# A change to a kernel

A Trainium2 kernel in raw Bass. Each change is traced through the code before it is run; then its result is given, and at the end why.

## The inputs

From the reference program:

~~~python
D_MODEL = 1024
BATCH = 1
SEQ = 512
DEPTH = 1
N_META = 16
GRID_W = 64
NA_WIN_ROWS = 8
NA_WIN_COLS = 16
NA_HEADS = 8
NA_HEAD_DIM = 64
NA_WIDTH = NA_HEADS * NA_HEAD_DIM
GLA_HEADS = 4
GLA_DK = 64
GLA_DV = 128
GLA_KW = GLA_HEADS * GLA_DK
GLA_VW = GLA_HEADS * GLA_DV
GLA_GATE_RANK = 16
GLA_GATE_TAU = 16.0
GLA_CHUNK = 64
MIX_WIDTH = NA_WIDTH + GLA_VW
IN_COLS = 3 * NA_WIDTH + 2 * GLA_KW + 2 * GLA_VW + 2 * GLA_GATE_RANK
D_FF = 2816
CONV_W = 3
RMS_EPS = 1e-6
N_HEADS = 8
HEAD_DIM = 64
ATTN_WIDTH = N_HEADS * HEAD_DIM
IDX_HEADS = 8
IDX_DIM = 64
TOPK_MAX = 256
Q_BLOCK = 128
CONV_CH = 512
CONV_WIDTH = 31
D_FF_2 = -(-8 * D_MODEL // (3 * 256)) * 256
N_MOD = 6
EPS = 1e-6
_drawn_inputs = setup_inputs
def setup_inputs(seed=0):
    out = dict(first_inputs(seed))
    for name, value in second_inputs(seed + 1).items():
        if name != "x":
            out[name + "_2"] = value
    return out
def setup_inputs(seed=0):
    import zlib
    import numpy as np
    out = dict(_drawn_inputs(seed))
    spreads = {}
    factors = {'ffn_conv_b': 3.201,
     'norm_mix_g_2': 8.0,
     'b_dw_2': 23.913,
     'conv_ln_g_2': 37.753,
     'conv_ln_b_2': 39.032,
     'norm_ffn_g_2': 8.0,
     'b_ada_2': 4.335,
     'norm_final_g_2': 7.697}
    for name, (base, spread) in spreads.items():
        noise = np.random.default_rng([zlib.crc32(name.encode()), seed]).standard_normal(out[name].shape)
        drawn = base * np.exp(spread * noise) if base else spread * noise
        out[name] = __import__('jax').numpy.asarray(drawn.astype(out[name].dtype))
    for name, factor in factors.items():
        out[name] = (out[name] * factor).astype(out[name].dtype)
    return out
~~~

## The kernel

This version passes the check below. Parts that the changes do not touch are left out, as marked.

~~~python
import numpy as np
import concourse.bass as bass
from concourse import mybir
from contextlib import ExitStack
F32 = mybir.dt.float32
F32R = mybir.dt.float32r
I32 = mybir.dt.int32
ALU = mybir.AluOpType
ACT = mybir.ActivationFunctionType
AX = mybir.AxisListType
P = 128
D = 1024
KD = D // P
SEQ = 512
META = 16
T = META + SEQ
EPS = 1e-6
GRID_W, GRID_R = 64, 8
# ... lines 19 to 31 left out
RING = 3
BLK = 8
ADA_RING = 4
# ... lines 35 to 48 left out
U0 = {}
_at = 0
for _n, _w in UNITS:
    U0[_n] = _at
    _at += _w
NUNIT = _at
T0 = {}
_at = 0
for _n, _w in UNITS:
    T0[_n] = _at
# ... lines 59 to 66 left out
def build(nc, wstream, ada, hT, vecs, consts, masks, scanm, bias, up, out):
    ctx = ExitStack()
    with ctx:
        def sb(name, shape, at, dt=F32):
            return nc.alloc_sbuf_tensor_at(name, shape, dt, offset=at)
# ... lines 72 to 79 left out
        uhi = sb("uhi", [P, KD, T], at, F32R); at += KD * T * 4
        ulo = sb("ulo", [P, KD, T], at, F32R); at += KD * T * 4
        raw = sb("raw", [P, RING, BLK * P], at); at += RING * BLK * P * 4
        whi = sb("whi", [P, RING, BLK * P], at, F32R); at += RING * BLK * P * 4
        wlo = sb("wlo", [P, RING, BLK * P], at, F32R); at += RING * BLK * P * 4
        vec = sb("vec", [P, NVEC], at); at += -(-4 * NVEC // 64) * 64
        ident = sb("ident", [P, P], at); at += 512
# ... lines 87 to 90 left out
        def arena(offset):
            return A0 + offset
# ... lines 93 to 101 left out
        rinv = small[:, 96:104]
        ssn = small[:, 104:105]
        rstdn = small[:, 105:106]
        top8 = small[:, 112:120]
        row_sum = small[:, 120:136].rearrange("p (b h) -> p b h", b=2)
        o = 0
# ... lines 108 to 113 stand in the diff
        KEND = o
        kend = sb("kend", [P, 4, T], arena(o)); o += 8448
        QDEC = o
        qdec = sb("qdec", [P, 4, T], arena(o)); o += 8448
        KINV = o
        kinv = sb("kinv", [P, 4, T], arena(o)); o += 8448
# ... lines 120 to 122 left out
        TX = o
# ... lines 124 to 136 left out
        S = sb("S", [P, 2, NCHUNK, 2, DV], U_AT + 10240)
# ... lines 138 to 143 left out
        vT = sb("vT", [P, 4, T], arena(TX))
# ... lines 145 to 171 left out
        q2 = sb("q2_", [P, 4, SEQ], arena(20992))
        k2 = sb("k2_", [P, 4, SEQ], arena(29184))
        qi2 = sb("qi2_", [P, 4, SEQ], arena(37376))
        ki2 = sb("ki2_", [P, SEQ], arena(45568))
        v2 = sb("v2_", [P, 4, 512], arena(47616))
# ... lines 177 to 179 left out
        wi2 = sb("wi2_", [P, 4, 8], arena(55808))
# ... lines 181 to 184 left out
        pt2 = sb("pt2", [P, 2, SEQ], arena(83072))
        otok2 = sb("otok2", [P, 512], arena(87168))
        sq4 = sb("sq4", [P, 2, T], arena(76928))
        ub4 = sb("ub4", [P, 2, T], arena(81152))
        rstd4 = sb("rstd4", [P, T], arena(85376))
        dtab = sb("dtab", [P, 896], arena(89216))
# ... lines 191 to 196 stand in the diff
        G = ctx.enter_context(nc.psum_tensor("G", [P, 2, 2, 512], F32))
        B4 = ctx.enter_context(nc.psum_tensor("B4", [P, 4, 512], F32))
        def norm_halves(W):
            return (1, W) if W <= 512 else (2, W // 2)
        ROWS4 = [(0, META + SEQ // 2), (META + SEQ // 2, SEQ // 2)]
# ... lines 202 to 209 left out
        def _(sp):
# ... lines 211 to 219 left out
            for n in range(RING):
                load_unit(n, n, None)
            sp.dma_start(ident[:, :], consts[:, 0:P]).then_inc(s["ident_in"], 16)
# ... lines 223 to 228 left out
            with sp.Fori(1, NUNIT // RING) as i:
                for r in range(RING):
                    load_unit(RING * i + r, r, RING * i + r - (RING - 1))
            for n in range(NUNIT // RING * RING, NUNIT):
                load_unit(n, n % RING, n - (RING - 1))
# ... lines 234 to 238 left out
        def _(pool):
            pool.memset(one_col[:, :], 1.0).then_inc(s["one_col"], 1)
            pool.wait_ge(s["one_col"], 1)
            def split_unit(n, i, arrived):
                pool.wait_ge(s[f"unit_in{i}"], arrived)
                pool.tensor_tensor(whi[:, i, :], raw[:, i, :], one_col[:, 0:1].broadcast_to([P, BLK * P]),
                                   ALU.mult).then_inc(s["unit_hi"], 1)
                pool.wait_ge(s["unit_hi"], n + 1)
                pool.tensor_tensor(wlo[:, i, :], raw[:, i, :], whi[:, i, :].bitcast(F32), ALU.subtract)\
                    .then_inc(s["unit_split"], 1)
            for n in range(RING):
                split_unit(n, n, 16)
            with pool.Fori(1, NUNIT // RING) as i:
                for r in range(RING):
                    pool.wait_ge(s["unit_used"], RING * i + r - (RING - 1))
                    split_unit(RING * i + r, r, 16 * i + 16)
            for n in range(NUNIT // RING * RING, NUNIT):
                pool.wait_ge(s["unit_used"], n - (RING - 1))
                split_unit(n, n % RING, 16 * (n // RING) + 16)
        @block.tensor
        def _(pe):
            def sums(norm):
                r, W = NORMS[norm]
                nh, hw = norm_halves(W)
                for k in range(KD):
                    pe.wait_ge(s["sq_done"], KD * r + k + 1)
                    for x in range(nh):
                        last = pe.matmul(B4[:, x, 0:hw], ones[:, :], scratch(norm)[0][:, k % 2, x * hw:(x + 1) * hw],
# ... lines 267 to 270 left out
            def unit_ready(n):
                pe.wait_ge(s["unit_split"], n + 1)
            def tile_free(t, at_least=2):
                pe.wait_ge(s["evac_done"], t - 1)
            def product(dst, slot, blocks, hi, lo, off, W, first=True, last=True, ready=None, halves=None):
                nh, hw = norm_halves(W)
                halves = halves or [(x * hw, hw) for x in range(nh)]
                for i, (b, k) in enumerate(blocks):
                    if ready:
                        ready(k)
                    for j, (w, u) in enumerate(((whi, hi), (whi, lo), (wlo, hi))):
                        for x, (x0, xw) in enumerate(halves):
                            ins = pe.matmul(dst[:, x, 0:xw], w[:, slot, b * P:(b + 1) * P],
                                            u[:, k, off + x0:off + x0 + xw],
                                            start=(first and i == 0 and j == 0),
                                            stop=(last and i == len(blocks) - 1 and j == 2))
                return ins
            def fm_tile(n, t, off=0, W=T, group=None, halves=None):
                unit_ready(n)
                if t >= 2:
                    tile_free(t)
# ... lines 292 to 306 stand in the diff
                for i in range(dict(UNITS)[name]):
                    fm_tile(U0[name] + i, T0[name] + i, group="mix_pre" if name == "z" else None)
            pe.wait_ge(s["up_in"], 16)
            pe.wait_ge(s["evac_done"], T0["z"] + 1)
            def gate_logits(j):
                if j >= 2:
                    pe.wait_ge(s["gate_x"], j - 1)
                for x in range(2):
                    last = pe.matmul(B4[:, 2 * (j % 2) + x, 0:T // 2], upt[:, j * P:(j + 1) * P],
                                     zT[:, x * (T // 2):(x + 1) * (T // 2)], start=True, stop=True)
# ... lines 317 to 353 stand in the diff
                    bank = 2 * (i % 2) + d
                    if i >= 2:
                        pe.wait_ge(s["state_done"], 4 * (i - 1))
                    else:
                        pe.wait_ge(s["by_token_done"], 10)
                    for hh in range(GLA_H):
                        hp, par = hh // 2, hh % 2
                        last = pe.matmul(B4[par * DK:(par + 1) * DK, bank, hp * DV:(hp + 1) * DV],
                                         kendT[p0:p0 + n, tile, (2 * d + hp) * P + par * DK:(2 * d + hp) * P + (par + 1) * DK],
                                         vgl[p0:p0 + n, tile, hh * DV:(hh + 1) * DV], start=True, stop=True)
                    last.then_inc(s["ds_ps"], 1)
            pe.wait_ge(s["state_done"], 4 * (NCHUNK - 1))
            for i in range(5):
                n, t0 = (P, META + P * i) if i < 4 else (META, 0)
                if i >= 2:
                    pe.wait_ge(s["amat_done"], i - 1)
                for par in range(2):
                    bank = 2 * (i % 2) + par
                    for d in range(2):
                        for hp in range(2):
                            last = pe.matmul(B4[0:n, bank, (2 * d + hp) * P:(2 * d + hp) * P + n],
                                             kinv[par * DK:(par + 1) * DK, 2 * d + hp, t0:t0 + n],
                                             qdec[par * DK:(par + 1) * DK, 2 * d + hp, t0:t0 + n],
# ... lines 377 to 381 left out
                if i == 0:
                    pe.wait_ge(s["evac_done"], T0["g_gl"] + 4)
                chunks = (2 * i + 1, 2 * i + 2) if i < 4 else (0,)
                for par in range(2):
                    for hp in range(2):
                        hh = 2 * hp + par
                        pe.matmul(G[:, i % 2, par, hp * P:hp * P + n], vgl[0:n, i, hh * DV:(hh + 1) * DV],
                                  Amat[0:n, i % 2, (2 * par + hp) * P:(2 * par + hp) * P + n],
                                  start=True, stop=False)
                        for x, c in enumerate(chunks):
# ... lines 392 to 408 left out
            def na_scores(st):
# ... lines 410 to 413 left out
                for par in range(2):
                    bank = 2 * (st % 2) + par
# ... lines 416 to 483 left out
            for i in range(8):
                fm_tile(U0["w_o"] + i, T0["w_o"] + i, FT0, FT, group="mix" if i == 0 else None)
            sums("mix_post")
            sums("ffn_pre")
            def ffn_pair(name, p, x, group=None, W=FT):
                for half in range(2):
                    n = U0[name] + 2 * p + half
                    t = T0[name] + 2 * p + half
                    pe.wait_ge(s["unit_split"], n + 1)
                    pe.wait_ge(s["evac_done"], t - 1)
                    product(G[:, (T0[name] + half) % 2], (U0[name] + 2 * x + half) % RING, [(k, k) for k in range(KD)],
                            uhi, ulo, 0, W,
                            ready=(lambda k: split_ready(group, k)) if group and half == 0 else None)\
                        .then_inc(s["unit_used"], 1)
# ... lines 498 to 503 left out
            def ffn_out(name):
                pe.wait_ge(s["ylow_done"], JF * (1 if name == "ffn_out" else 2))
                with pe.Fori(0, KD // 2) as i:
                    for r in range(2):
                        for x in range(3):
                            pe.wait_ge(s["unit_split"], 6 * i + (U0[name] + 3 * r + x + 1))
                            if x == 0:
                                pe.wait_ge(s["evac_done"], 2 * i + (T0[name] + r - 1))
                            ks = range(BLK * x, min(BLK * (x + 1), JF))
                            product(G[:, (T0[name] + r) % 2], (U0[name] + 3 * r + x) % RING,
                                    [(k - BLK * x, k) for k in ks], yhi, ylo, 0, SEQ, first=(x == 0), last=(x == 2))\
                                .then_inc(s["unit_used"], 1)
# ... lines 516 to 520 left out
            for m in range(NMOD * KD):
                last = pe.matmul(B4[:, 3, m:m + 1], ada_acc[:, m * P:(m + 1) * P], ones[:, 0:1], start=True, stop=True)
            last.then_inc(s["mod_ps"], 1)
            sums("mix2")
            for i in range(8):
                fm_tile(U0["u2"] + i, T0["u2"] + i, 0, SEQ, group="mix2" if i == 0 else None)
# ... lines 527 to 566 stand in the diff
                par = hh % 2
                if q >= 2:
                    pe.wait_ge(s["s2_read"], q - 1)
                elif q == 0:
                    pe.wait_ge(s["ln_read"], 1)
                    pe.wait_ge(s["lnv_read"], 1)
                pe.matmul(B4[:, q % 2, 0:P * (b + 1)], q2[par * 64:(par + 1) * 64, hh // 2, P * b:P * (b + 1)],
                          k2[par * 64:(par + 1) * 64, hh // 2, 0:P * (b + 1)], start=True, stop=True)\
                    .then_inc(s["s2_ps"], 1)
            def transposes2(q):
# ... lines 577 to 580 left out
                for c in range(b + 1):
                    last = pe.transpose(G[:, q % 2, 1, c * P:(c + 1) * P], S2[:, q % 3, c * P:(c + 1) * P], ident[:, :])
                last.then_inc(s["t2_ps"], 1)
            def values2(q):
# ... lines 585 to 588 left out
                for c in range(b + 1):
                    last = pe.matmul(B4[:, 2 + b % 2, hh * 64:(hh + 1) * 64], pt2[:, q % 2, c * P:(c + 1) * P],
                                     v2[:, c, hh * 64:(hh + 1) * 64], start=(c == 0), stop=(c == b))
                last.then_inc(s["o2_ps"], 1)
            def turn2(b):
                pe.wait_ge(s["otok2_done"], b + 1)
                for f in range(4):
                    last = pe.transpose(B4[:, 2 + b % 2, f * P:(f + 1) * P], otok2[:, f * P:(f + 1) * P], ident[:, :])
                last.then_inc(s["turned2"], 1)
            for q in range(37):
                if q < 32:
                    scores2(q)
                    if q % 4 == 1:
                        gate_tile("gb2", q // 4)
# ... lines 603 to 608 left out
            for i in range(8):
                n, hi, lo = U0["proj2"] + i, (ah, ch)[i % 2], (al, cl)[i % 2]
                unit_ready(n)
                if i == 0:
                    pe.wait_ge(s["al_done"], 16)
                    pe.wait_ge(s["evac_done"], T0["proj2"])
                if i == 1:
                    pe.wait_ge(s["cl_done"], 4)
                for ct in range(2):
                    t = T0["proj2"] + 2 * i + ct
                    pe.wait_ge(s["evac_done"], t - 3)
                    last = product(G[:, t % 2, (t // 2) % 2:(t // 2) % 2 + 1], n % RING, [(4 * ct + k, k) for k in range(4)],
                                   hi, lo, 0, SEQ)
                last.then_inc(s["unit_used"], 1)
            for i in range(8):
# ... lines 624 to 626 left out
                if i < 2:
                    pe.wait_ge(s["evac_done"], T0["out2"])
                product(G[:, t % 2], n % RING, [(k, k) for k in range(KD)], mh, ml, 0, SEQ,
                        ready=(lambda k: pe.wait_ge(s["ml_done"], k + 1)) if i == 0 else None)\
                    .then_inc(s["unit_used"], 1)
# ... lines 632 to 636 left out
        def _(act):
            def squares(norm, src, ready):
                r, W = NORMS[norm]
                for k in range(KD):
# ... lines 641 to 643 left out
                    act.activation(scratch(norm)[0][:, k % 2, 0:W], src(k), ACT.Square).then_inc(s["sq_done"], 1)
            def root(norm):
# ... lines 646 to 649 left out
                act.activation(rstd[:, 0:W].rearrange("p (x w) -> p x w", x=nh), B4[:, 0:nh, 0:hw], ACT.Ln,
                               bias=v("eps"), scale=1.0 / D).then_inc(s["ln_done"], 1)
                act.wait_ge(s["ln_done"], r + 1)
                act.activation(rstd[:, 0:W], rstd[:, 0:W], ACT.Exp, scale=-0.5).then_inc(s["rstd_done"], 1)
            def high(group, norm, off, shift=None):
                W = NORMS[norm][1]
                for k in range(KD):
                    act.wait_ge(s["u_done"], KD * {"mix_pre": 0, "ffn_pre": 1, "mix2": 2, "ffn2": 3}[norm] + k + 1)
                    if shift is None:
                        ins = act.activation(uhi[:, k, off:off + W], scratch(norm)[1][:, k % 2, 0:W], ACT.Copy)
                    else:
                        ins = act.activation(uhi[:, k, off:off + W], scratch(norm)[1][:, k % 2, 0:W], ACT.Identity,
                                             bias=shift(k))
                    ins.then_inc(s["uhi_done"], 1)
            def tile_ready(n):
                act.wait_ge(s["unit_used"], n + 1)
            def evac(name, i, dst, func=ACT.Copy, rows=P, W=T, **kw):
                n, t = U0[name] + i, T0[name] + i
                nh, hw = norm_halves(W)
                tile_ready(n)
                act.activation(dst.rearrange("p (x w) -> p x w", x=nh), G[0:rows, t % 2, 0:nh, 0:hw], func, **kw)\
                    .then_inc(s["evac_done"], 1)
# ... lines 672 to 678 left out
            evac("z", 0, zT[:, :], rows=32)
            for i in range(2):
                evac("q_gl", i, qgl[:, i, :])
            for i in range(2):
                evac("k_gl", i, kgl[:, i, :])
            def gate(j):
                b = j % 2
                act.wait_ge(s["gate_x"], j + 1)
                act.activation(te[:, b, :], tx[:, b, :], ACT.Abs).then_inc(s["act_step"], 1)
                act.wait_ge(s["act_step"], 2 * j + 1)
                act.activation(te[:, b, :], te[:, b, :], ACT.Exp, scale=-1.0).then_inc(s["act_step"], 1)
# ... lines 690 to 692 left out
                act.activation(te[:, b, :], kend[:, j, :], ACT.Exp, scale=1.0 / 16).then_inc(s["gate_eb"], 1)
                ends = (META - 1, META + CHUNK - 1) if j < 2 else (0, META)
                act.activation(dec[:, j, 0:1], kend[:, j, ends[0]:ends[0] + 1], ACT.Exp, scale=1.0 / 16)
                act.activation(dec[:, j, 1:NCHUNK], kend[:, j, ends[1]:ends[1] + CHUNK * (NCHUNK - 2) + 1:CHUNK], ACT.Exp,
                               scale=1.0 / 16)
                act.wait_ge(s["gate_used"], 2 * j + 1)
# ... lines 699 to 714 stand in the diff
                to = dst[:, META:T].rearrange("p (c r) -> p r c", r=GRID_R)
                act.activation(dst[:, 0:META], G[:, t % 2, 0, 0:META], ACT.Copy)
# ... lines 717 to 729 stand in the diff
                n = P if i < 4 else META
                act.wait_ge(s["by_token_ps"], i + 1)
                act.activation(vna[0:n, i, :], B4[0:n, i % 4, :], ACT.Copy).then_inc(s["by_token_done"], 1)
            for i in range(5):
                n = P if i < 4 else META
                act.wait_ge(s["by_token_ps"], i + 6)
                if i == 0:
                    act.wait_ge(s["unit_used"], U0["g_gl"] + 4)
                act.activation(kendT[0:n, i, :], B4[0:n, (i + 5) % 4, :], ACT.Copy).then_inc(s["by_token_done"], 1)
            for i in range(5):
                n, t0 = (P, META + P * i) if i < 4 else (META, 0)
                act.wait_ge(s["ogl_ps"], i + 1)
                for par in range(2):
                    ins = act.activation(oT[:, par:4:2, t0:t0 + n],
                                         G[:, i % 2, par, 0:2 * P].rearrange("p (a n) -> p a n", a=2)[:, :, 0:n], ACT.Copy)
                ins.then_inc(s["ogl_done"], 1)
            act.wait_ge(s["ogl_done"], 5)
            for hh in range(GLA_H + 1):
# ... lines 748 to 751 left out
                if hh >= 1:
# ... lines 753 to 756 left out
                    act.activation(grs[:, g % 2, :].rearrange("p (x w) -> p x w", x=2), G[:, g % 2, :, 0:T // 2], ACT.Ln,
                                   bias=v("eps"), scale=1.0 / DV).then_inc(s["gln_done"], 1)
                    act.wait_ge(s["gln_done"], g + 1)
                    act.activation(grs[:, g % 2, :], grs[:, g % 2, :], ACT.Exp, scale=-0.5).then_inc(s["grs_done"], 1)
# ... lines 761 to 771 left out
            def na_turned(a, n=P):
                act.wait_ge(s["na_turned"], a + 1)
                for f in range(4):
                    if a < 4:
                        dst = onaT[:, f, META:T].rearrange("p (r c) -> p c r", r=GRID_R)[:, 16 * a:16 * a + 16, :]
                        src = G[:, 1, a % 2, f * P:(f + 1) * P].rearrange("p (c r) -> p c r", r=GRID_R)
                    else:
                        dst, src = onaT[:, f, 0:META], G[:, 1, 0, f * P:f * P + n]
                    ins = act.activation(dst, src, ACT.Copy, scale=v("na_gain", f))
                ins.then_inc(s["na_evac"], 1)
            def na_root(a, n=P):
# ... lines 783 to 785 left out
                act.activation(rstdn[0:n], ssn[0:n], ACT.Ln, bias=vec[0:n, VCOL["eps"]:VCOL["eps"] + 1],
                               scale=1.0 / 512).then_inc(s["na_ln"], 1)
                act.wait_ge(s["na_ln"], a + 1)
                act.activation(rstdn[0:n], rstdn[0:n], ACT.Exp, scale=-0.5).then_inc(s["na_rstd"], 1)
            def na_pt_evac(st):
# ... lines 791 to 795 left out
                act.activation(pt[0:META, st % 2, 0, 384:512], G[0:META, 0, 0, 384:512], ACT.Copy).then_inc(s["na_pt0"], 1)
# ... lines 797 to 808 left out
            act.activation(pt[0:META, 0, 0, 0:P], B4[0:META, 2, 0:P], ACT.Copy).then_inc(s["meta_pt"], 1)
            na_root(4, META)
            na_turned(4, META)
            for k in range(KD):
                if k < 4:
                    src = onaT[:, k, :]
                else:
                    act.wait_ge(s["ogl_out"], k - 3)
                    src = oT[:, k - 4, :]
                if k == 0:
                    act.wait_ge(s["na_evac"], 5)
                act.activation(uhi[:, k, :], src, ACT.Copy).then_inc(s["uhi_done"], 1)
# ... lines 821 to 823 left out
            squares("mix_post", lambda k: m1[:, k, :], lambda k: act.wait_ge(s["evac_done"], T0["w_o"] + k + 1))
# ... lines 825 to 828 left out
            def ffn_evac(name, p, x, half, dst, func=ACT.Copy, W=FT):
                act.wait_ge(s["unit_used"], U0[name] + 2 * p + (half + 1))
                nh, hw = norm_halves(W)
                act.activation(dst.rearrange("p (x w) -> p x w", x=nh), G[:, (T0[name] + half) % 2, 0:nh, 0:hw], func)\
                    .then_inc(s["evac_done"], 1)
# ... lines 834 to 843 left out
            def ffn_high(p, x, before):
                act.wait_ge(s["yf_done"], p + (before + 1))
                act.wait_ge(s["yf_done"], 1)
                act.activation(yhi[:, bass.ds(p, 1), :].rearrange("p a n -> p (a n)"), yf[:, x, :], ACT.Copy)\
# ... lines 848 to 853 left out
            for c in range(KD):
# ... lines 855 to 859 left out
                act.wait_ge(s["unit_used"], U0["ffn_out"] + 3 * c + 3)
                act.activation(m2[:, c, :], G[:, t % 2, 0, :], ACT.Copy).then_inc(s["evac_done"], 1)
            squares("ffn_post", lambda k: m2[:, k, :], lambda k: act.wait_ge(s["evac_done"], T0["ffn_out"] + k + 1))
            root("ffn_post")
            act.wait_ge(s["mod_ps"], 1)
            act.activation(mod, B4[:, 3, 0:NMOD * KD], ACT.Copy).then_inc(s["mod_done"], 1)
# ... lines 866 to 871 left out
            for j in range(4):
                evac("u2", 2 * j, z2[:, j, CONV_W - 1:CONV_W - 1 + SEQ], W=SEQ)
                if j >= 2:
                    act.wait_ge(s["z_done"], j - 1)
                evac("u2", 2 * j + 1, sgm[:, j % 2, :], ACT.Sigmoid, W=SEQ)
# ... lines 877 to 897 stand in the diff
                act.wait_ge(s["idx_ps"], e + 1)
                if e >= 2:
                    act.wait_ge(s["idx_acc"], e - 1)
# ... lines 901 to 913 stand in the diff
            act.activation(lnr[:, :], lnr[:, :], ACT.Exp, scale=-0.5).then_inc(s["lnr_done"], 1)
            for j in range(4):
                act.wait_ge(s["lnx_done"], j + 1)
                if j >= 2:
                    act.wait_ge(s["cl_done"], j - 1)
# ... lines 919 to 925 stand in the diff
            def exp2(q):
                b, hh = q // 8, q % 8
                act.wait_ge(s["nmx2"], q + 1)
                if hh == 0 and b >= 2:
                    act.wait_ge(s["rinv2"], b - 1)
                act.activation(S2[:, q % 3, 0:P * (b + 1)], S2[:, q % 3, 0:P * (b + 1)], ACT.Exp,
                               bias=nmx[:, q % 3:q % 3 + 1], accum_out=row_sum[:, b % 2, hh:hh + 1]).then_inc(s["p2_done"], 1)
            def pt2_evac(q):
# ... lines 934 to 937 left out
                act.activation(pt2[:, q % 2, 0:P * (b + 1)], G[:, q % 2, 1, 0:P * (b + 1)], ACT.Copy)\
                    .then_inc(s["pt2_done"], 1)
            for q in range(37):
                if q < 32 and q % 4 == 1:
# ... lines 942 to 944 left out
                    evac("gb2", i, sgb[i // 4][:, i % 4, :], W=SEQ)
# ... lines 946 to 949 left out
                if q >= 12 and q % 8 == 4:
                    b = q // 8 - 1
                    act.wait_ge(s["turned2"], b + 1)
                    for f in range(4):
                        act.activation(ah[:, f, P * b:P * (b + 1)], B4[:, 2 + b % 2, f * P:(f + 1) * P], ACT.Copy)\
                            .then_inc(s["ah_done"], 1)
            act.wait_ge(s["evac_done"], T0["gb2"] + 8)
            for half in sgb:
                act.activation(half[:, :, :], half[:, :, :], ACT.Sigmoid).then_inc(s["sgb_done"], 1)
            for i in range(4):
                for br in range(2):
                    tile_ready(U0["proj2"] + 2 * i + br)
                    if i >= 1:
                        act.wait_ge(s["ml_done"], 2 * i)
                    for ct in range(2):
                        t = T0["proj2"] + 4 * i + 2 * br + ct
                        act.activation(yab[:, 2 * br + ct, :], G[:, t % 2, (t // 2) % 2, :], ACT.Copy)\
                            .then_inc(s["evac_done"], 1)
                for ct in range(2):
                    c = 2 * i + ct
                    act.wait_ge(s["mrg_done"], c + 1)
                    act.activation(mh[:, c, :], yab[:, ct, :], ACT.Copy).then_inc(s["mh_done"], 1)
            def residual_tiles(name, per, scale, before, rt):
                for c in range(KD):
                    t = T0[name] + c
                    act.wait_ge(s["unit_used"], U0[name] + per * (c + 1))
                    if c >= 2:
                        act.wait_ge(s["h_done"], before + c - 1)
                    act.activation(rt[:, c % 2, :], G[:, t % 2, 0, :], ACT.Copy, scale=scale(c)).then_inc(s["evac_done"], 1)
# ... lines 979 to 997 left out
        def _(dve):
            step = [0]
            def link(ins):
                step[0] += 1
                ins.then_inc(s["dve_step"], 1)
                dve.wait_ge(s["dve_step"], step[0])
            def normalise(norm, group, off, hoff, gain, shift=None):
# ... lines 1005 to 1008 left out
                for k in range(KD + 1):
# ... lines 1010 to 1014 left out
                    if k >= 1:
                        q = k - 1
                        dve.wait_ge(s["uhi_done"], base + q + 1)
                        if shift is None:
                            ins = dve.tensor_tensor(ulo[:, q, off:off + W], ub[:, q % 2, 0:W],
                                                    uhi[:, q, off:off + W].bitcast(F32), ALU.subtract)
                        else:
                            ins = dve.scalar_tensor_tensor(ulo[:, q, off:off + W], ub[:, q % 2, 0:W], shift(q),
                                                           uhi[:, q, off:off + W].bitcast(F32), ALU.add, ALU.subtract)
                        ins.then_inc(s["ulo_done"], 1)
# ... lines 1025 to 1036 left out
            for j in range(4):
                b, hp, fwd = j % 2, j % 2, j < 2
                dve.wait_ge(s["gate_ps"], j + 1)
                dve.tensor_scalar(tx[:, b, :].rearrange("p (x w) -> p x w", x=2), B4[:, 2 * b:2 * b + 2, 0:T // 2],
                                  v("gate_bias", j), None, ALU.add).then_inc(s["gate_x"], 1)
# ... lines 1042 to 1046 left out
                if j == 0:
                    dve.wait_ge(s["evac_done"], T0["k_gl"] + 2)
# ... lines 1049 to 1061 left out
                dve.tensor_tensor(kend[:, j, :], kgl[:, hp, :], tx[:, b, :], ALU.mult).then_inc(s["kend_done"], 1)
            dve.wait_ge(s["unit_used"], U0["g_gl"] + 4)
# ... lines 1064 to 1091 left out
            dve.wait_ge(s["evac_done"], T0["g_gl"] + 4)
# ... lines 1093 to 1099 left out
            def na_soft(st):
# ... lines 1101 to 1104 left out
                bank = 2 * (st % 2)
# ... lines 1106 to 1163 left out
            for k in range(KD):
                dve.wait_ge(s["uhi_done"], KD * SPLITS["mix"] + k + 1)
                src = onaT[:, k, :] if k < 4 else oT[:, k - 4, :]
                dve.tensor_tensor(ulo[:, k, :], src, uhi[:, k, :].bitcast(F32), ALU.subtract).then_inc(s["ulo_done"], 1)
# ... lines 1168 to 1171 left out
            def conv3(p, x, half, early):
                src, dst = ((av, tv), (ag, tg))[half]
                w = lambda k: vec[:, bass.ds(VCOL["cw"] + 44 * k + half + 2 * p, 1)]
                taps = [src[:, x, META - FT0 - 1 + k:META - FT0 - 1 + k + SEQ] for k in range(3)]
                dve.wait_ge(s["evac_done"], 2 * p + (T0["ffn_in"] + half + 1))
# ... lines 1177 to 1204 left out
            for m in range(NMOD * KD):
# ... lines 1206 to 1208 left out
                if k == 0:
                    ins = dve.tensor_scalar(acc, ada_in[:, m % ADA_RING, :], csilu[:, k:k + 1], None, ALU.mult)
                else:
                    dve.wait_ge(s["ada_used"], m - NMOD + 1)
                    ins = dve.scalar_tensor_tensor(acc, ada_in[:, m % ADA_RING, :], csilu[:, k:k + 1], acc,
                                                   ALU.mult, ALU.add)
                ins.then_inc(s["ada_used"], 1)
# ... lines 1216 to 1223 left out
            for j in range(4):
                dve.wait_ge(s["evac_done"], T0["u2"] + 2 * j + 2)
# ... lines 1226 to 1237 left out
            for j in range(4):
                k = CONV_W - 1
                dve.wait_ge(s["tap_done"], 4 * k + (j - 3))
                dve.scalar_tensor_tensor(cacc[:, j, :], z2[:, j, k:k + SEQ], v("w_dw", 4 * k + j), cacc[:, j, :],
                                         ALU.mult, ALU.add).then_inc(s["conv31_done"], 1)
# ... lines 1243 to 1249 stand in the diff
                    dve.wait_ge(s["relu_done"], e + 1)
                    r = sgm[:, e % 2, 0:P * (b + 1)]
                    w = wi2[:, b, j:j + 1]
                    if j == 0:
                        ins = dve.tensor_scalar(scx(b), r, w, None, ALU.mult)
                    else:
                        ins = dve.scalar_tensor_tensor(scx(b), r, w, scx(b), ALU.mult, ALU.add)
                    ins.then_inc(s["idx_acc"], 1)
# ... lines 1258 to 1260 left out
            for j in range(4):
                dve.scalar_tensor_tensor(cacc[:, j, :], B4[:, 0, :], -1.0 / CONV_CH, cacc[:, j, :], ALU.mult, ALU.add)\
# ... lines 1263 to 1285 left out
            def soft2(q):
# ... lines 1287 to 1294 left out
                dve.scalar_tensor_tensor(x, B4[:, q % 2, 0:W], 64 ** -0.5, x, ALU.mult, ALU.add).then_inc(s["s2_read"], 1)
# ... lines 1296 to 1320 left out
            for i in range(4):
                dve.wait_ge(s["evac_done"], T0["proj2"] + 4 * (i + 1))
# ... lines 1323 to 1333 left out
            def add_residual(name, rt):
                for c in range(KD):
                    dve.wait_ge(s["evac_done"], T0[name] + c + 1)
# ... lines 1337 to 1339 left out
            def ffn2_dve(p, x):
                dve.wait_ge(s["evac_done"], 2 * p + (T0["ffn_in2"] + 2))
# ... lines 1342 to 1352 left out
def _columns(w, cols):
    cols = list(cols)
# ... lines 1355 to 1370 left out
def layout(x):
# ... lines 1372 to 1380 left out
    q2, k2, v2, qi, ki, wi, u2, ga, gb = np.cumsum([0, 512, 512, 512, 512, 64, 8, 1024, 1024])
# ... lines 1382 to 1406 left out
    ident = np.eye(P, dtype=np.float32)
# ... lines 1408 to 1410 left out
        lo, W = na_window(a)
# ... lines 1412 to 1446 left out
~~~

## The check

Each version is built for the chip and then run in the instruction-level simulator with its race detector on. The run must end, and the outputs must be finite and agree with the reference within bounds. A version can fail by a data race, a semaphore race, a deadlock, NaN or inf, wrong values, a read of memory that it has not written, or a refusal by the build. The simulator fills memory that was never written with NaN and refuses most reads of bytes that still belong to an earlier tile. The race detector takes semaphore waits and drains, with what follows from them, as order. Queue order serves between TensorE's matmuls and transposes, except in the row-tile case below; on another engine it does not order a compute instruction's write after an earlier compute instruction's read, whatever the distance. It also counts as data races, when nothing orders them, two engines on one PSUM bank and 32-partition quadrant, reads included; two matmuls from different row tiles of one tiling mode into one bank and quadrant; and two Pool instructions in which different Q7 cores both read or both write the same 16 partitions, the cores being counted from each operand's start partition. A wait on an engine's compute instruction covers its earlier compute instructions. Most reads of SBUF or PSUM bytes last written under another tensor's name are refused, padding included.

## Change 1, to the kernel above

~~~diff
--- before.py
+++ after.py
@@ -108,6 +108,7 @@
         qna = sb("qna", [P, 4, T], arena(o)); o += 8448
         kna = sb("kna", [P, 4, T], arena(o)); o += 8448
         vna = sb("vna", [P, 5, 512], arena(o)); o += 10240
+        vglT = sb("vglT", [P, 4, T], arena(o - 10240))
         vgl = sb("vgl", [P, 5, 512], arena(o)); o += 10240
         sg = sb("sg", [P, 4, T], arena(o)); o += 8448
         biasn = sb("biasn", [P, NA_H, 48 * 8], arena(o)); o += 12288
@@ -191,6 +192,8 @@
         caus = sb("caus", [P, P], arena(92800))
         ah = sb("ah", [P, 4, SEQ], arena(93312), F32R)
         al = sb("al", [P, 4, SEQ], arena(101504), F32R)
+        v2T = sb("v2T", [P, 4, SEQ], arena(93312))
+        wi2T = sb("wi2T", [8, SEQ], arena(101504))
         lnt = sb("lnt", [P, 2, SEQ], arena(109696))
         lnr = sb("lnr", [P, SEQ], arena(113792))
         res = sb("res", [P, KD, SEQ], U_AT)
@@ -292,15 +295,6 @@
                 product(G[:, t % 2], n % RING, [(k, k) for k in range(KD)], uhi, ulo, off, W,
                         ready=(lambda k: split_ready(group, k)) if group else None, halves=halves)\
                     .then_inc(s["unit_used"], 1)
-            def tm_tile(n, t, places, cols=P):
-                unit_ready(n)
-                tile_free(t)
-                for dst, tok in places:
-                    for k in range(KD):
-                        for j, (w, u) in enumerate(((whi, uhi), (whi, ulo), (wlo, uhi))):
-                            ins = pe.matmul(dst, tok(u, k), w[:, n % RING, k * P:k * P + cols],
-                                            start=(k == 0 and j == 0), stop=(k == KD - 1 and j == 2))
-                ins.then_inc(s["unit_used"], 1)
             pe.wait_ge(s["ones_in"], 16)
             sums("mix_pre")
             for name in ("z", "q_gl", "k_gl"):
@@ -317,37 +311,39 @@
                 last.then_inc(s["gate_ps"], 1)
             gate_logits(0)
             gate_logits(1)
-            def natural(t):
-                return [(G[:, t % 2, 0, i * P:(i + 1) * P],
-                         lambda u, k, i=i: u[:, k, META + i * P:META + (i + 1) * P]) for i in range(4)] \
-                    + [(G[0:META, t % 2, 1, 0:P], lambda u, k: u[:, k, 0:META])]
-            for i in range(4):
-                tm_tile(U0["v_gl"] + i, T0["v_gl"] + i, natural(T0["v_gl"] + i))
+            def by_token(sig, src, i, bank):
+                n, t0 = (P, META + P * i) if i < 4 else (META, 0)
+                for f in range(4):
+                    last = pe.transpose(B4[0:n, bank, f * P:(f + 1) * P], src[:, f, t0:t0 + n], ident[:, :])
+                last.then_inc(s[sig], 1)
+            for i in range(4):
+                fm_tile(U0["v_gl"] + i, T0["v_gl"] + i)
                 if i < 2:
                     gate_logits(i + 2)
-            for name in ("q_na", "k_na", "v_na"):
-                for i in range(4):
-                    fm_tile(U0[name] + i, T0[name] + i, halves=ROWS4)
+            for i in range(4):
+                fm_tile(U0["q_na"] + i, T0["q_na"] + i, halves=ROWS4)
+            pe.wait_ge(s["gate_x"], 4)
+            pe.wait_ge(s["ident_in"], 16)
+            for i in range(4):
+                fm_tile(U0["k_na"] + i, T0["k_na"] + i, halves=ROWS4)
+                by_token("vgl_ps", vglT, i, i)
+            for i in range(4):
+                fm_tile(U0["v_na"] + i, T0["v_na"] + i, halves=ROWS4)
+                if i == 0:
+                    pe.wait_ge(s["vgl_done"], 1)
+                    by_token("vgl_ps", vglT, 4, 0)
             for i in range(4):
                 fm_tile(U0["g_gl"] + i, T0["g_gl"] + i)
-            pe.wait_ge(s["ident_in"], 16)
             pe.wait_ge(s["evac_done"], T0["v_na"] + 4)
             for i in range(5):
-                n, t0 = (P, META + P * i) if i < 4 else (META, 0)
+                pe.wait_ge(s["vgl_done"], 5)
                 if i >= 4:
                     pe.wait_ge(s["by_token_done"], i - 3)
-                for f in range(4):
-                    last = pe.transpose(B4[0:n, i % 4, f * P:(f + 1) * P], vT[:, f, t0:t0 + n], ident[:, :])
-                last.then_inc(s["by_token_ps"], 1)
-            for j in range(4):
-                pe.wait_ge(s["kend_done"], j + 1)
+                by_token("by_token_ps", vT, i, i % 4)
+            pe.wait_ge(s["kend_done"], 4)
             for i in range(5):
-                n, t0 = (P, META + P * i) if i < 4 else (META, 0)
                 pe.wait_ge(s["by_token_done"], i + 2)
-                for j in range(4):
-                    last = pe.transpose(B4[0:n, (i + 5) % 4, j * P:(j + 1) * P], kend[:, j, t0:t0 + n], ident[:, :])
-                last.then_inc(s["by_token_ps"], 1)
-            pe.wait_ge(s["evac_done"], T0["v_gl"] + 4)
+                by_token("by_token_ps", kend, i, (i + 5) % 4)
             for i in range(NCHUNK - 1):
                 for d, c in ((0, i), (1, NCHUNK - 1 - i)):
                     tile, p0, n, _t = chunk_place(c)
@@ -527,40 +523,46 @@
             for i in range(4):
                 fm_tile(U0["qi2"] + i, T0["qi2"] + i, 0, SEQ)
             fm_tile(U0["ki2"], T0["ki2"], 0, SEQ)
-            def blocks(t, cols=P):
-                return [(G[:, t % 2, 0, i * P:i * P + cols], lambda u, k, i=i: u[:, k, i * P:(i + 1) * P])
-                        for i in range(4)]
-            tm_tile(U0["wi2"], T0["wi2"], blocks(T0["wi2"], 8), 8)
-            for name in ("q2", "k2"):
+            fm_tile(U0["wi2"], T0["wi2"], 0, SEQ)
+            for name in ("q2", "k2", "v2"):
                 for i in range(4):
                     fm_tile(U0[name] + i, T0[name] + i, 0, SEQ)
-            for i in range(4):
-                tm_tile(U0["v2"] + i, T0["v2"] + i, blocks(T0["v2"] + i))
+                    if name == "q2" and i == 1:
+                        for f in range(4):
+                            last = pe.transpose(B4[:, 0, 8 * f:8 * f + 8], wi2T[:, f * P:(f + 1) * P], ident[0:8, 0:8])
+                        last.then_inc(s["wi2_ps"], 1)
             def gate_tile(name, i):
                 fm_tile(U0[name] + i, T0[name] + i, 0, SEQ)
+            gate_tile("ga2", 0)
+            pe.wait_ge(s["wi2_done"], 1)
+            pe.wait_ge(s["evac_done"], T0["v2"] + 4)
+            for i in range(4):
+                for f in range(4):
+                    last = pe.transpose(B4[:, i, f * P:(f + 1) * P], v2T[:, f, i * P:(i + 1) * P], ident[:, :])
+                last.then_inc(s["v2_ps"], 1)
             for e in range(24):
                 b, j = 1 + e // 8, e % 8
                 par = j % 2
-                if e == 0:
-                    pe.wait_ge(s["evac_done"], T0["wi2"] + 1)
-                if e >= 4:
+                if e < 4:
+                    pe.wait_ge(s["v2_done"], e + 1)
+                else:
                     pe.wait_ge(s["relu_done"], e - 3)
                 pe.matmul(B4[:, e % 4, 0:P * (b + 1)], qi2[par * 64:(par + 1) * 64, j // 2, P * b:P * (b + 1)],
                           ki2[par * 64:(par + 1) * 64, 0:P * (b + 1)], start=True, stop=True)\
                     .then_inc(s["idx_ps"], 1)
                 if e % 6 == 5:
-                    gate_tile("ga2", e // 6)
+                    gate_tile("ga2", e // 6 + 1)
             pe.wait_ge(s["relu_done"], 24)
             for j in range(4):
                 pe.wait_ge(s["conv31_done"], j + 1)
                 last = pe.matmul(B4[:, 0, :], ones[:, :], cacc[:, j, :], start=(j == 0), stop=(j == 3))
             last.then_inc(s["ln_ps"], 1)
-            gate_tile("ga2", 4)
+            gate_tile("ga2", 5)
             for j in range(4):
                 pe.wait_ge(s["lnsq_done"], j + 1)
                 last = pe.matmul(B4[:, 1, :], ones[:, :], lnt[:, j % 2, :], start=(j == 0), stop=(j == 3))
                 last.then_inc(s["lnsq_used"], 1)
-            for i in range(5, 8):
+            for i in range(6, 8):
                 gate_tile("ga2", i)
             def scores2(q):
                 b, hh = q // 8, q % 8
@@ -699,16 +701,9 @@
                 act.activation(te[:, b, :], kend[:, j, :], ACT.Exp, scale=-1.0 / 16).then_inc(s["gate_eb"], 1)
                 act.wait_ge(s["gate_b"], 2 * j + 2)
                 act.activation(tx[:, b, :], tx[:, b, :], ACT.Exp, scale=1.0 / 16).then_inc(s["gate_ed"], 1)
-            def evac_tokens(name, i, dst):
-                t = T0[name] + i
-                tile_ready(U0[name] + i)
-                act.activation(dst[:, 0:4, i * P:(i + 1) * P],
-                               G[:, t % 2, 0, :].rearrange("p (a n) -> p a n", a=4), ACT.Copy)
-                act.activation(dst[0:META, 4, i * P:(i + 1) * P], G[0:META, t % 2, 1, 0:P], ACT.Copy)\
-                    .then_inc(s["evac_done"], 1)
             for i in range(4):
                 gate(i)
-                evac_tokens("v_gl", i, vgl)
+                evac("v_gl", i, vglT[:, i, :])
             def evac_columns(name, i, dst):
                 t = T0[name] + i
                 tile_ready(U0[name] + i)
@@ -717,13 +712,20 @@
                 act.activation(to[:, 0:4, :], G[:, t % 2, 0, META:META + 256].rearrange("p (r c) -> p r c", r=4), ACT.Copy)
                 act.activation(to[:, 4:8, :], G[:, t % 2, 1, 0:256].rearrange("p (r c) -> p r c", r=4), ACT.Copy)\
                     .then_inc(s["evac_done"], 1)
+            def vgl_evac(i):
+                n = P if i < 4 else META
+                act.wait_ge(s["vgl_ps"], i + 1)
+                act.activation(vgl[0:n, i, :], B4[0:n, i % 4, :], ACT.Copy).then_inc(s["vgl_done"], 1)
             for i in range(4):
                 evac_columns("q_na", i, qna[:, i, :])
             for i in range(4):
                 evac_columns("k_na", i, kna[:, i, :])
+                vgl_evac(i)
             act.wait_ge(s["kend_done"], 4)
             for i in range(4):
                 evac_columns("v_na", i, vT[:, i, :])
+                if i == 0:
+                    vgl_evac(4)
             for i in range(4):
                 evac("g_gl", i, sg[:, i, :], ACT.Silu)
             for i in range(5):
@@ -877,21 +879,23 @@
             for i in range(4):
                 evac("qi2", i, qi2[:, i, :], W=SEQ)
             evac("ki2", 0, ki2[:, :], W=SEQ)
-            t = T0["wi2"]
-            tile_ready(U0["wi2"])
-            act.activation(wi2[:, :, :], G[:, t % 2, 0, :].rearrange("p (a n) -> p a n", a=4)[:, :, 0:8], ACT.Copy,
-                           scale=8 ** -0.5).then_inc(s["evac_done"], 1)
+            evac("wi2", 0, wi2T[:, :], rows=8, W=SEQ)
             for i in range(4):
                 evac("q2", i, q2[:, i, :], W=SEQ)
+                if i == 1:
+                    act.wait_ge(s["wi2_ps"], 1)
+                    act.activation(wi2[:, :, :], B4[:, 0, 0:32].rearrange("p (a n) -> p a n", a=4), ACT.Copy,
+                                   scale=8 ** -0.5).then_inc(s["wi2_done"], 1)
             for i in range(4):
                 evac("k2", i, k2[:, i, :], W=SEQ)
             for i in range(4):
-                t = T0["v2"] + i
-                tile_ready(U0["v2"] + i)
-                act.activation(v2[:, :, i * P:(i + 1) * P], G[:, t % 2, 0, :].rearrange("p (a n) -> p a n", a=4), ACT.Copy)\
-                    .then_inc(s["evac_done"], 1)
+                evac("v2", i, v2T[:, i, :], W=SEQ)
             def gate_evac(i):
                 evac("ga2", i, sga[:, i, :], W=SEQ)
+            gate_evac(0)
+            for i in range(4):
+                act.wait_ge(s["v2_ps"], i + 1)
+                act.activation(v2[:, i, :], B4[:, i, :], ACT.Copy).then_inc(s["v2_done"], 1)
             act.wait_ge(s["z_done"], 4)
             for e in range(24):
                 b = 1 + e // 8
@@ -901,13 +905,13 @@
                 act.activation(sgm[:, e % 2, 0:P * (b + 1)], B4[:, e % 4, 0:P * (b + 1)], ACT.Relu, scale=64 ** -0.5)\
                     .then_inc(s["relu_done"], 1)
                 if e % 6 == 5:
-                    gate_evac(e // 6)
+                    gate_evac(e // 6 + 1)
             for j in range(4):
                 act.wait_ge(s["lnc_done"], j + 1)
                 if j >= 2:
                     act.wait_ge(s["lnsq_used"], j - 1)
                 act.activation(lnt[:, j % 2, :], cacc[:, j, :], ACT.Square).then_inc(s["lnsq_done"], 1)
-            gate_evac(4)
+            gate_evac(5)
             act.wait_ge(s["lnsq_used"], 4)
             act.activation(lnr[:, :], B4[:, 1, :], ACT.Ln, bias=v("eps"), scale=1.0 / CONV_CH).then_inc(s["lnv_read"], 1)
             act.wait_ge(s["lnv_read"], 1)
@@ -919,7 +923,7 @@
                 act.activation(lnt[:, j % 2, :], cacc[:, j, :], ACT.Silu, bias=v("ln_b", j)).then_inc(s["silu_done"], 1)
                 act.wait_ge(s["silu_done"], j + 1)
                 act.activation(ch[:, j, :], lnt[:, j % 2, :], ACT.Copy).then_inc(s["ch_done"], 1)
-            for i in range(5, 8):
+            for i in range(6, 8):
                 gate_evac(i)
             act.wait_ge(s["evac_done"], T0["ga2"] + 8)
             act.activation(sga[:, :, :], sga[:, :, :], ACT.Sigmoid).then_inc(s["sga_done"], 1)
@@ -1243,7 +1247,7 @@
             def scx(b):
                 first = (0, 0, 256, 640)[b]
                 return scb[:, first:first + P * (b + 1)]
-            dve.wait_ge(s["evac_done"], T0["wi2"] + 1)
+            dve.wait_ge(s["wi2_done"], 1)
             e = 0
             for b in range(1, 4):
                 for j in range(8):
~~~

### Trace

1. Hunks in order.
- `vglT` [P,4,T] is placed at `arena(o - 10240)`, which is `vna`'s start.
- `v2T` is placed on `ah`, and `wi2T` [8,SEQ] on `al`.
- `tm_tile` is removed.
- PE, first part: v_gl becomes `fm_tile`. `by_token` transposes fill B4 banks under `vgl_ps`. The `evac_done` v_gl wait goes, and the `ident_in` wait moves up.
- PE, second part: wi2 and v2 become `fm_tile` plus transposes into B4 (`wi2_ps`, `v2_ps`). ga2 tile 0 moves ahead of the index loop and the later ga2 numbers shift by one.
- ACT: `evac` into the T buffers, then copies out of B4 (`vgl_done`, `wi2_done`, `v2_done`). Gate evacuations are renumbered.
- DVE: the wait becomes `wi2_done` 1.

2. Weight orientation. Does `product` use the same unit layout? `tm_tile` read `w[:, n % RING, k*P:k*P+cols]` as moving with K on partitions; `fm_tile` reads the same block as stationary. The result is features on partitions and tokens on columns. For wi2 the stationary takes all 128 columns where 8 were used. `split_unit` multiplies all `BLK * P` columns, so those bytes are written, and `rows=8` keeps only output rows 0 to 7. The contents of the other columns cannot reach a kept row.

3. v_gl tiles. W=528 gives two halves of 264, in `G[:, t%2, 0]` and `[.., 1]`, one bank each with its own start. `evac("v_gl", i, vglT[:, i, :])` reads `G[0:128, t%2, 0:2, 0:264]`, in matching shape. `tile_free(t)` still covers the evacuation of tile t-2.

4. Are all four feature rows of `vglT` ready at the first transpose? With i=0, `fm_tile` for k_na 0 has t = T0["k_na"] and waits for `evac_done` >= t-1 = T0["v_gl"]+7. That exceeds T0["v_gl"]+4, so every v_gl evacuation is complete.

5. Bank reuse in B4, first part. Gate logits use banks 0-1 (even j) and 2-3 (odd j), read by the DVE `tensor_scalar` that increments `gate_x`. `pe.wait_ge(s["gate_x"], 4)` precedes any transpose, so DVE has finished with all four.
- `vgl_ps` i=0..3 fills banks 0..3.
- i=4 fills bank 0 after `vgl_done` 1, the evacuation of bank 0.
- `by_token_ps` i=0..3 reuses banks 0..3 after `vgl_done` 5; i=4 takes bank 0 after `by_token_done` 1.
- kend i=0 takes bank 1 after `by_token_done` 2, i=3 takes bank 0 after 5, and i=4 takes bank 1 after 6.
Each wait names the previous reader of that bank, so the PSUM page's bank × quadrant collision, which also catches reads against writes, has no opening.

6. Does this part hang? ACT runs gate(0), v_gl 0 up to gate(3), v_gl 3. gate(2) needs `gate_x` 3, hence gate_logits(2), issued after v_gl 0, which needs only the k_gl 0 evacuation. gate_logits(3) follows v_gl 1, which needs k_gl 1. `gate_x` 4 on PE comes after q_na 3, and ACT reaches q_na only after gate(3). ACT then alternates k_na i with `vgl_evac(i)`, while PE issues fm k_na i then by_token i. k_na 2 needs the k_na 0 evacuation, which ACT does before `vgl_evac(0)`. On v_na 0, PE waits for `vgl_done` 1 and posts `vgl_ps` 5; ACT waits for that after evacuating v_na 0. ACT's preceding `kend_done` 4 wait rests on DVE's gate loop, which the printed lines tie to earlier gate work. The progress is acyclic.

7. Overlay of `vglT` and `vna`. The first ACT write of `vna` waits for `by_token_ps` 1, a PE instruction behind all five vglT transposes, so the old reads are over. `vna` is rewritten as [0:128, 0..3] and [0:16, 4], under its own name. `vglT` reaches byte 8448, 256 bytes into `vna` slot 4; partitions 16 and up there keep vglT bytes. The printed writes cover only 16 rows for that tile, as before the change, so a read of the rest would already have met unwritten bytes. The NA reads are left out.

8. `vgl` contents. Old: `dst[:, 0:4, i*P:...]`, token tile then feature. New: `vgl[0:n, i, :]` from `B4[0:n, i%4, f*P + feature]`, the same map, with META rows in tile 4. The state matmul's removed `evac_done` wait is replaced by `vgl_done` 5, met earlier on PE.

9. wi2. At q2 i=1, `fm_tile` waits for `evac_done` >= T0["q2"], which equals T0["wi2"]+1, so `wi2T` is written exactly in time. The transpose takes [8,128] with `ident[0:8, 0:8]`, giving [128,8] at `B4[:, 0, 8f:8f+8]`; K=8 matches on both operands. All 32 columns are written before ACT reads `[0:32]`, and wi2[p,f,h] is the weight of token 128f+p with scale 8 ** -0.5 kept. Bank 0's earlier reader, the mix2 root, precedes u2 through the split chain. The four transposes share one row tile. DVE then waits for `wi2_done`.

10. v2. After `evac_done` T0["v2"]+4 and `wi2_done` 1, PE fills banks 0..3. Bank 3's earlier reader, ACT's `mod` copy, is behind those ACT increments. Index products e=0..3 wait for `v2_done` e+1, the reader of bank e; e=4 onward wait for `relu_done` e-3. The dropped T0["wi2"]+1 wait is implied by the larger one, which covers qi2 and ki2 too. Different row tiles (par 0 and 64) go to banks of different parity.

11. Gate renumbering. PE: 0 early; e=5, 11, 17, 23 give 1, 2, 3, 4; then 5; then 6, 7. ACT prints the same order. ga2 2 at e=11 needs the evacuation of ga2 0, done before the loop. PE issues ga2 0 before the v2 transposes and ACT evacuates it before waiting for `v2_ps`, so neither blocks the other.

12. Could early writes hit live bytes? `v2T` spans 93312 to 101504 and `wi2T` starts at 101504. Printed neighbours are `caus`, ending at 93312, and `lnt` at 109696. `ah` is first written at q=12, after ACT's `v2_ps` waits; `al` follows `ah`. `sga[:, 0, :]` is now written before `z_done` 4. The address of `sga` is left out, but it must coexist with `z2`, `cacc` and `sgm`, all still used at its old first write at e=5, so those cannot be under it.

13. The six new semaphore names have no declaration in the diff, and the code that makes `s` is left out. No printed line shows a fixed list, so no fault rests on it.

14. Weighing: no printed line gives an unordered pair, a cycle or a foreign-name read. The riskiest new access is ACT's `vna` write over `vglT`, closed by `act.wait_ge(s["by_token_ps"], i + 1)` behind the vglT transposes on PE. Next comes reuse of the B4 gate banks, closed by `gate_x` 4. The forecast is that this version passes.

Verdict before the run: it passes the check (chance of passing: 88 in 100).

### Result

The version passed the check.

## Why change 1 passed

A near version failed with a data race:

~~~text
RaceCondition: Single-core race (core 0)
READ(v2T_141) without proper synchronization with prior op WRITE(v2T_141) which is Activation instruction #484, but this READ is only synchronized with Activation instructions through #483.
Prior Instruction I-7284 : ACT Activation wait:S[unit_used]>=127 out=[dt.float32@v2T_141_set+1536:[[2048, 128], [1, 512]]] in=[dt.float32@G_set:[[2048, 128], [1, 512]], 0, 1, 0] func=ActivationFunctionType.Copy  update:S[evac_done]++1
[cut]
~~~

From that version to this one:

~~~diff
--- before.py
+++ after.py
@@ -536,4 +536,5 @@
             gate_tile("ga2", 0)
             pe.wait_ge(s["wi2_done"], 1)
+            pe.wait_ge(s["evac_done"], T0["v2"] + 4)
             for i in range(4):
                 for f in range(4):
~~~

The place closest to breaking is the first read of `v2T` by the transposes. `gate_tile("ga2", 0)` comes just before and calls `fm_tile`, whose `tile_free(t)` waits only for `s["evac_done"], t - 1`. With ga2 tile 0 following v2's four tiles, as ACT evacuates them, t - 1 is T0["v2"] + 3: three v2 evacuations. The fourth, `evac("v2", 3, v2T[:, 3, :])`, is left unordered, yet the f = 3 transpose of every i reads it. `wi2_done` 1 cannot help, since ACT posts it after q2 tile 1, before any v2 evacuation.

The added line `pe.wait_ge(s["evac_done"], T0["v2"] + 4)` raises the count by that one. The near version lacks only this line, and its message names the pair: a write at `v2T_141_set+1536`, which is 3 × 512, row 3, by Activation #484, while the read is synchronized only through #483. The deciding rule is in the check and the message: a read of what another engine wrote must be ordered by a wait that reaches the writer. The Trainium skill's architecture page agrees that engines run in parallel and synchronize only through semaphores. A simulator pass settles nothing about the chip; not run there.

The trace in hindsight. The forecast was right. Step 10 decided it, by setting `evac_done` T0["v2"]+4 ahead of the v2 transposes. It did not notice that the preceding `gate_tile("ga2", 0)` gives only T0["v2"]+3, and step 14 ranked the `vna` overlay and the gate banks as the riskiest places, passing over this wait. One premise of step 12 is false by the printed lines: `z2` is not still in use at the old first write of `sga` at e=5. There ACT has waited for `idx_acc` 4, which DVE posts behind its `conv31_done` instructions, the last printed reads of `z2`, so the argument from coexistence holds for `cacc` and `sgm` only. Steps 7, 12 and 13 rested partly on left-out lines: the NA reads of `vna`, the writer of `al`, the address of `sga` and the declaration of the new semaphores. The result settles these doubts for the checker.

To carry over. When a tile evacuated to SBUF is then read by TensorE, check that the wait covers the last evacuation: a slot-reuse wait of the form t - 1 in the next tile leaves the newest one uncovered.
